# A change to a kernel

A Trainium2 kernel in raw Bass for eight cores. Each change is traced through the code before it is run; then its result is given, and at the end why.

## The inputs

From the reference program:

~~~python
D_MODEL = 1024
BATCH = 8
SEQ = 4096
DEPTH = 1
CHUNK = 64
POOL_WINDOWS = (2, 4, 8, 16)
N_POOL_GROUPS = len(POOL_WINDOWS)
POOL_WIDTH = D_MODEL // 2
POOL_GROUP_DIM = POOL_WIDTH // N_POOL_GROUPS
SSM_HEAD_DIM = 64
SSM_WIDTH = 3 * D_MODEL // 2
SSM_HEADS = SSM_WIDTH // SSM_HEAD_DIM
SSM_GROUPS = 4
SSM_STATE = 128
CONV_WIDTH = 4
MIX_WIDTH = POOL_WIDTH + SSM_WIDTH
CONV_CHANNELS = SSM_WIDTH + 2 * SSM_GROUPS * SSM_STATE
IN_PROJ_WIDTH = POOL_WIDTH + SSM_WIDTH + CONV_CHANNELS + SSM_HEADS
D_FF = 2816
FFN_RES_WEIGHT = 0.5
N_SUBLAYERS = 3
NORM_EPS = 1e-5
def setup_inputs(seed: int = 0) -> dict:
    key = jax.random.key(seed)
    ks = jax.random.split(key, 24)
    f32 = jnp.float32
    nrm = lambda k, shape, scale: jax.random.normal(k, shape, f32) * scale
    dt0 = jnp.exp(jax.random.uniform(ks[14], (DEPTH, SSM_HEADS), f32, np.log(1e-3), np.log(1e-1)))
    return {
        "x": nrm(ks[0], (BATCH, SEQ, D_MODEL), 1.0),
        "c": nrm(ks[1], (BATCH, D_MODEL), 1.0),
        "w_ada": nrm(ks[2], (DEPTH, D_MODEL, N_SUBLAYERS * 3 * D_MODEL), 0.5 * D_MODEL ** -0.5),
        "b_ada": nrm(ks[3], (DEPTH, N_SUBLAYERS * 3 * D_MODEL), 0.01),
        "norm_g": 1.0 + nrm(ks[4], (DEPTH, N_SUBLAYERS, D_MODEL), 0.02),
        "ffn1_in": nrm(ks[5], (DEPTH, D_MODEL, 2 * D_FF), D_MODEL ** -0.5),
        "ffn1_out": nrm(ks[6], (DEPTH, D_FF, D_MODEL), D_FF ** -0.5),
        "w_in": nrm(ks[7], (DEPTH, D_MODEL, IN_PROJ_WIDTH), D_MODEL ** -0.5),
        "w_pool": nrm(ks[8], (DEPTH, N_POOL_GROUPS, POOL_GROUP_DIM, POOL_GROUP_DIM), POOL_GROUP_DIM ** -0.5),
        "pool_scale": 1.0 + nrm(ks[9], (DEPTH, POOL_WIDTH), 0.02),
        "conv_w": nrm(ks[10], (DEPTH, CONV_WIDTH, CONV_CHANNELS), CONV_WIDTH ** -0.5),
        "conv_b": nrm(ks[11], (DEPTH, CONV_CHANNELS), 0.01),
        "dt_bias": dt0 + jnp.log(-jnp.expm1(-dt0)),
        "a_log": jnp.log(jax.random.uniform(ks[12], (DEPTH, SSM_HEADS), f32, 1.0, 16.0)),
        "d_skip": 1.0 + nrm(ks[13], (DEPTH, SSM_HEADS), 0.1),
        "ssm_norm_g": 1.0 + nrm(ks[15], (DEPTH, SSM_WIDTH), 0.02),
        "w_out": nrm(ks[16], (DEPTH, MIX_WIDTH, D_MODEL), MIX_WIDTH ** -0.5),
        "ffn2_in": nrm(ks[17], (DEPTH, D_MODEL, 2 * D_FF), D_MODEL ** -0.5),
        "ffn2_out": nrm(ks[18], (DEPTH, D_FF, D_MODEL), D_FF ** -0.5),
        "final_g": 1.0 + nrm(ks[19], (D_MODEL,), 0.02),
    }
~~~

## The kernel

This version passes the check below. Parts that the changes do not touch are left out, as marked.

~~~python
from contextlib import ExitStack
import numpy as np
import concourse.bass as bass
import concourse.mybir as mybir
from concourse.bass_utils import run_bass_kernel_spmd
F32 = mybir.dt.float32
BF16 = mybir.dt.bfloat16
AF = mybir.ActivationFunctionType
ALU = mybir.AluOpType
D = 1024
KC = 8
S = 4096
T = 512
MT = 4
DFF = 2816
NJ = 22
NH = 24
EPS = 1e-5
NT = 8
# ... lines 20 to 29 stand in the diff
        self.at = {k: (i + 1) * step for i, k in enumerate(keys)}
    def __getitem__(self, key):
        return self.at[key]
def ffn_in_steps(t, f):
    return [s for j in range(NJ) for s in (("a", t, f, j), ("b", t, f, j))]
def ffn_out_steps(t, f):
# ... lines 36 to 52 stand in the diff
    for name, off in reversed(ITEM_STEPS):
# ... lines 54 to 79 stand in the diff
            L.append(("ada", 8 + n // 3))
        if n == 38:
            L += [("adg", 0), ("adf", 1), ("wc",)]
        if s[0] == "o" and s[4] == 2:
            L.append(("sq", 0, 1, s[3]))
    L += [("x1",), ("nm", 0, 1)] + norm_apply(0, 1)
    for t in range(NT):
        groups = in_proj_steps(t)
        xq = x_steps(t + 1) if t + 1 < NT else []
        dts = [("d0", t), ("d1", t), ("d2", t), ("d3", t)]
        if t == 0:
# ... lines 91 to 132 stand in the diff
                extra.setdefault(46 + 2 * n, []).append(dts[n])
            for n, s in enumerate(ffn_in_steps(t - 1, 1) + ffn_out_steps(t - 1, 1)):
                L.append(s)
                if n < len(rest):
                    L += rest[n]
                L += extra.get(n, [])
                if t > 1 and s[0] == "o" and s[4] == 2:
                    L.append(("sq", t - 1, 3, s[3]))
        ft, ff = (t + 1, 0) if t + 1 < NT else (t - 1, 1)
        ffn = ffn_in_steps(ft, ff) + ffn_out_steps(ft, ff)
        ys = y_steps(t - 1) if 0 < t < NT - 1 else []
        for sl in range(max(NSLOTS, len(ffn))):
            if sl < len(ffn):
                s = ffn[sl]
                L.append(s)
                if s[0] == "o" and s[4] == 2:
                    L.append(("sq", ft, 1 if ff == 0 else 3, s[3]))
            if t == 0 and sl % 3 == 1 and sl // 3 < 16:
                L.append(("ada", 20 + sl // 3))
            if t == 0 and sl == 50:
                L += [("adg", 1), ("adf", 2), ("adg", 2)]
            if t == 1 and sl < 8:
                L.append(("sq", 0, 3, sl))
            if sl < NSLOTS:
                L += ssd_slot(t, sl)
            if 0 < t < NT - 1 and sl == (10 if t == 1 else 4):
                L.append(("fs", t - 1))
            if ys and sl >= 13 and sl % 6 == 1 and (sl - 13) // 6 < 8:
                L += ys[(sl - 13) // 6]
        if t == NT - 1:
            L.append(("fs", t - 1))
        nhs = norm_apply(t + 1, 1)
# ... lines 165 to 174 stand in the diff
    L += [("nm", t, 2)] + norm_apply(t, 2)
    ys = y_steps(t - 1)
    for n, s in enumerate(ffn_in_steps(t, 1)):
        L.append(s)
        if n % 5 == 4 and n // 5 < 8:
            L += ys[n // 5]
    for s in ffn_out_steps(t, 1):
        L.append(s)
        if s[4] == 2:
            L.append(("sq", t, 3, s[3]))
    L.append(("fs", t))
    for g in y_steps(t):
        L += g
    return L
def step_units(s):
    k = s[0]
    if k in ("a", "b"):
        return "F", [(k, s[2], s[3] // 2)]
    if k == "o":
        return "F", [("o", s[2], s[3] // 2, s[4])]
    if k == "up":
        return "M", [("up", s[2] // 2)]
    if k == "cv":
        return "M", [("cv", s[2] // 2)]
    if k == "z":
        return "M", [("z", s[2], 0), ("z", s[2], 1)]
    if k == "mo":
        return "M", [("mo", s[2] // 2, s[3])]
    if k == "ada":
        return "M", [("ada", s[1])]
    return None, []
def unit_rows(name):
    return 6 if name[0] == "o" and name[3] == 2 else 8
class Plan:
    def __init__(self):
        core = plan_steps()
        depth = {"F": RF, "M": RM}
        self.name = {"F": [], "M": []}
        self.unit = {}
        self.last_step = {}
        cur = {}
        for s in core:
            ring, names = step_units(s)
            for nm in names:
                inst = (ring, nm, s[1] if s[0] != "ada" else 0)
                if inst not in cur:
                    cur[inst] = len(self.name[ring])
                    self.name[ring].append(nm)
                self.unit.setdefault(s, []).append(cur[inst])
                self.last_step[ring, cur[inst]] = s
# ... lines 225 to 236 stand in the diff
        self.conv = {}
        self.first = {}
        for s in steps:
            if s[0] == "ld":
                nm = self.name[s[1]][s[2]]
                if (s[1], nm) not in self.first:
                    self.first[s[1], nm] = s[2]
                    self.conv[s[1], s[2]] = len(self.conv)
        self.conv_units = list(self.conv)
        done = steps.index(("cs", 1, 19))
        at = [steps.index(("ld",) + ru) for ru in self.conv_units]
        self.c_late = min(c for c in range(3, len(at)) if at[c - 3] > done)
        self.stage_buf = {}
        for c in range(len(self.conv_units)):
            for b in range(2):
                n = (2 * c + b) % 6
# ... lines 253 to 259 stand in the diff
            k = s[0]
            uses = []
            if k in ("a", "b", "y", "ada", "fs") or (k == "o" and s[4] == 0):
                uses = [(s, nf % 3)]
                nf += 1
            elif k in ("up", "cv", "z", "pl", "q", "nm", "d0", "d2") or (k == "mo" and s[3] == 0):
                uses = [(s, 3 + nm_ % 5)]
                nm_ += 1
            elif k in fixed:
                uses = [(s, fixed[k])]
            if k == "s1":
                uses.append((("yo",) + s[1:], 6))
            for key, b in uses:
                self.bank[key] = b
                self.before[key] = held.get(b)
                held[b] = key
        seen = {}
        self.stage_prev = {}
        for c in range(len(self.conv_units)):
            for b in range(2):
                self.stage_prev[c, b] = seen.get(self.stage_buf[c, b])
                seen[self.stage_buf[c, b]] = (c, b)
# ... lines 282 to 284 left out
        for s in steps:
            if s[0] == "sq" and s[3] == 0:
                self.acc_prev[s[1:3]] = acc
                acc = s[1:3]
            if s[0] in ("a", "nh"):
                self.th_prev[s] = th.get(s[3] % 2)
                th[s[3] % 2] = s
        nms = [s[1:] for s in steps if s[0] == "nm"]
        self.rstd_prev = {nms[i]: nms[i - 1] for i in range(1, len(nms))}
        self.sq_n = {s[1:]: n for n, s in enumerate([s for s in steps if s[0] == "sq" and s[3] > 0])}
        self.sq_list = [s[1:] for s in steps if s[0] == "sq" and s[3] > 0]
    def keys(self, kind, cond=None):
        return [s[1:] for s in self.steps if s[0] == kind and (cond is None or cond(s))]
def build_program():
    nc = bass.Bass("TRN2", target_bir_lowering=False, dynamic_dma_scratch_size=1024)
    P = Plan()
# ... lines 301 to 326 left out
    def unit_src(name):
# ... lines 328 to 333 left out
        if k == "mo":
            return wov[:, name[2] * 8:name[2] * 8 + 8, name[1] * 256:name[1] * 256 + 256]
        if k == "ada":
            return wav[:, :, name[1] * 256:name[1] * 256 + 256]
        if k == "up":
            o = name[1] * 256
        elif k == "cv":
# ... lines 341 to 344 left out
    with ExitStack() as st:
        sb = lambda name, shape, dt: st.enter_context(nc.sbuf_tensor("sb_" + name, shape, dt))
        def sig(name, keys, step=1):
            return Sig(st.enter_context(nc.semaphore("s_" + name)), keys, step)
        scr_dram = {}
        for ring in ("F", "M"):
            for name in dict.fromkeys(P.name[ring]):
                if name[0] != "ada":
# ... lines 353 to 379 left out
        xT = sb("xT", [128, 3, KC, T], F32)
        xin = sb("xin", [128, D], F32)
        xout = sb("xout", [128, 2, D], F32)
        hTf = sb("hTf", [128, KC, T], BF16)
        gT = sb("gT", [128, NJ, T], BF16)
        xbc = sb("xbc", [128, 20, T], BF16)
        ring = {"F": sb("ringF", [128, RF, 8, 256], BF16), "M": sb("ringM", [128, RM, 8, 256], BF16)}
        sz = sb("sz", [128, MT, 1536], BF16)
        ymP = sb("ymP", [128, 4, T], BF16)
        sqb = sb("sqb", [128, 2, T], F32)
        th = sb("th", [128, 2, T], F32)
        acc = sb("acc", [128, T], F32)
        rstd = sb("rstd", [128, T], F32)
        state = sb("state", [128, NH, 64], F32)
        state_bf = sb("state_bf", [128, NH, 64], BF16)
        dtc = sb("dtc", [128, 8, MT * NH], F32)
        mix = sb("mix", [128, 6720], F32)
        hTm = mix[:, 0:2048].bitcast(BF16).rearrange("p (k n) -> p k n", k=KC)
        raw = [mix[:, 2048 + 516 * i:2048 + 516 * i + 515] for i in range(2)]
        cacc = [mix[:, 3080 + 512 * i:3080 + 512 * (i + 1)] for i in range(2)]
        up = [mix[:, 4104 + 528 * i:4104 + 528 * (i + 1)] for i in range(2)]
# ... lines 401 to 411 left out
        PS = st.enter_context(nc.psum_tensor("PS", [128, 4096], F32))
        bank = lambda key, n=512: PS[:, P.bank[key] * 512:P.bank[key] * 512 + n]
# ... lines 414 to 423 left out
        dtr, dtv, av, csv, dec_out, cdec, dst_, dts = [dtc[:, i, :] for i in range(8)]
        m24 = lambda ap: ap.rearrange("p (m h) -> p m h", m=MT)
        hd = lambda ap, i: ap[:, (i // 4) * NH + (i % 4) * 6:(i // 4) * NH + (i % 4) * 6 + 6]
        bc6 = lambda ap: ap.unsqueeze(2).broadcast_to([128, 6, 64])
        flat = lambda ap: ap.rearrange("p h d -> p (h d)")
        p6 = lambda ap: ap.rearrange("p (h d) -> p h d", h=6)
        heads = lambda i: slice((i % 4) * 6, (i % 4) * 6 + 6)
        ck = lambda i: slice((i // 4) * 128, (i // 4) * 128 + 128)
        def wview(r, u):
            return ring[r][:, u % (RF if r == "F" else RM), :, :]
        def stage_view(c, b):
            n = P.stage_buf[c, b]
            if n < 2:
                v = xout[:, n, :]
            elif n < 6:
                v = xT[:, 2, 2 * (n - 2):2 * (n - 1), :].rearrange("p a b -> p (a b)")
            else:
                v = mix[:, 2048 + 1024 * (n - 6):3072 + 1024 * (n - 6)]
            return v.rearrange("p (a b) -> p a b", a=4)
        def x_rows(t, m):
            if t == 0:
                return xbc[:, 4 * m:4 * m + 4, :].rearrange("p a b -> p (a b)").bitcast(F32)
            if t == 1:
# ... lines 447 to 453 stand in the diff
        d_misc = sig("misc", range(10), 16)
        d_w = sig("w", range(3), 16)
        d_x01 = [[sig("x%d%d" % (t, m), [0], 16) for m in range(MT)] for t in range(2)]
        d_fg = sig("fg", [0], 16)
        d_x = sig("x", K("xl"), 16)
        d_out = [sig("out%d" % i, [k for k in K("ys") if k[1] % 2 == i], 16) for i in range(2)]
        d_ring = {}
        d_scr = {}
        for r, n in (("F", RF), ("M", RM)):
            lds = [s[2] for s in P.steps if s[0] == "ld" and s[1] == r]
            for i in range(n):
                d_ring[r, i] = sig("ring%s%d" % (r, i), [u for u in lds if u % n == i and (r, u) not in P.conv], 16)
                d_scr[r, i] = sig("scr%s%d" % (r, i), [u for u in lds if u % n == i and (r, u) in P.conv and P.name[r][u][0] != "ada"], 16)
        d_stg = [sig("stg%d" % i, [cb for cb in P.stage_buf if P.stage_buf[cb] == i], 16) for i in range(10)]
        p_vr = sig("p_vr", [1, 2])
        p_ada = sig("p_ada", K("ada"))
        p_q = sig("p_q", K("q"))
        p_nm = sig("p_nm", K("nm"))
        p_fs = sig("p_fs", K("fs"))
        p_y = sig("p_y", K("y"))
# ... lines 474 to 476 left out
        p_mo = sig("p_mo", K("mo"))
        p_up = sig("p_up", K("up"))
        p_cv = sig("p_cv", K("cv"))
        p_z = sig("p_z", K("z"))
        p_pl = sig("p_pl", K("pl"))
        p_dt = sig("p_dt", K("d0"))
        p_cs = sig("p_cs", K("d2"))
        p_T = sig("p_T", K("T"))
        p_s0 = sig("p_s0", K("s0"))
        p_s1 = sig("p_s1", K("s1"))
        p_yo = sig("p_yo", K("s1"))
        p_st = sig("p_st", K("st"))
        p_yd = sig("p_yd", K("yd"))
        p_yT = sig("p_yT", K("yT"))
        a_A = sig("a_A", [0])
        a_c = sig("a_c", [0])
        a_q = sig("a_q", K("q"))
        a_sq = sig("a_sq", K("sq"))
        a_h = sig("a_h", K("nh"))
        a_e = sig("a_e", K("a", lambda s: silu_by_exp(s[1], s[2])))
        a_ln = sig("a_ln", K("a", lambda s: silu_by_exp(s[1], s[2])))
        a_th = sig("a_th", [s[1:] for s in P.steps if s[0] == "b" and silu_by_exp(s[1], s[2]) or s[0] == "a" and not silu_by_exp(s[1], s[2])])
        a_nl = sig("a_nl", K("nm"))
        a_rs = sig("a_rs", K("nm"))
        a_yln = sig("a_yln", K("yn"))
        a_yrs = sig("a_yrs", K("yn"))
        a_fl = sig("a_fl", K("fs"))
        a_fs = sig("a_fs", K("fs"))
        a_up = sig("a_up", K("up"))
# ... lines 506 to 512 stand in the diff
        a_dec = sig("a_dec", K("d2"))
        a_dst = sig("a_dst", K("d3"))
        a_pxb = sig("a_pxb", K("T"))
        a_e0 = sig("a_e0", K("s0"))
        a_e1 = sig("a_e1", K("s1"))
        a_stb = sig("a_stb", K("sta"))
        a_ysq = sig("a_ysq", K("sq2"))
        a_yn = sig("a_yn", K("yn"))
        a_yT = sig("a_yT", K("yT"))
        v_id = sig("v_id", [0])
        v_vec = sig("v_vec", [1, 2])
        v_A = sig("v_A", [0])
        v_scb = sig("v_scb", [0])
        v_cast = sig("v_cast", range(len(conv_name)))
        v_ada = sig("v_ada", K("ada"))
        v_adf = sig("v_adf", K("adf"))
        v_adg = sig("v_adg", K("adg"))
        v_wc = sig("v_wc", [0])
        v_h = sig("v_h", K("nh"))
        v_w = sig("v_w", K("b", lambda s: silu_by_exp(s[1], s[2])))
        v_g = sig("v_g", K("b"))
        v_o = sig("v_o", K("o", lambda s: s[4] == 2))
        v_mo = sig("v_mo", K("mo", lambda s: s[3] == 1))
        v_cv = sig("v_cv", [k + (i,) for k in K("cv") for i in range(3)])
        v_pc = sig("v_pc", [(g, i) for g in range(4) for i in range(2)])
        v_pd = sig("v_pd", K("pd"))
# ... lines 539 to 543 left out
        v_smk = sig("v_smk", K("s0"))
        v_xd = sig("v_xd", K("s0"))
        v_xdd = sig("v_xdd", K("s0"))
        v_t1 = sig("v_t1", K("st"))
        v_sta = sig("v_sta", K("sta"))
        v_yt = sig("v_yt", K("yd"))
        v_y = sig("v_y", K("y"))
        g_z = sig("g_z", range(4))
        g_cast = sig("g_cast", [c for c in range(len(conv_name)) if by_pool(c, 0)])
        g_acc = sig("g_acc", K("sq", lambda s: s[3] > 0))
        g_halo = sig("g_halo", K("cv"))
        g_uh = sig("g_uh", K("pa"))
        g_ps = sig("g_ps", [k + (i,) for k in K("pa") for i in range(k[1] + 1)])
        g_uc = sig("g_uc", K("pd"))
        g_xsD = sig("g_xsD", K("s0"))
        g_M0 = sig("g_M0", K("s1"))
        g_cd = sig("g_cd", K("s1"))
        g_M1 = sig("g_M1", K("st"))
        g_ya = sig("g_ya", K("ya"))
        g_ym = sig("g_ym", K("ym"))
        def staged_done(e, c, b):
            if by_pool(c, b):
# ... lines 566 to 568 left out
        def unit_done(e, r, u):
# ... lines 570 to 576 left out
            elif s[0] == "mo":
                e.wait_ge(p_mo.sem, p_mo[s[1:]])
            elif s[0] == "up":
                e.wait_ge(p_up.sem, p_up[s[1:]])
            elif s[0] == "cv":
# ... lines 582 to 586 left out
        def slot_free(e, r, u):
            n = RF if r == "F" else RM
# ... lines 589 to 602 left out
        def th_free(e, key):
# ... lines 604 to 608 left out
            else:
                e.wait_ge(a_h.sem, a_h[prev[1:]])
        def sp_prog(e):
            def stage(c):
                name = conv_name[c]
                src = unit_src(name)
                for b in range(2):
# ... lines 616 to 618 left out
                    elif P.stage_buf[c, b] >= 6:
# ... lines 620 to 623 left out
                    sem = d_stg[P.stage_buf[c, b]].sem
                    e.dma_start(out=stage_view(c, b)[:, 0:rows, :], in_=src[:, 4 * b:4 * b + rows, :]).then_inc(sem, 16)
            def sp_load(r, u):
                name = P.name[r][u]
                n = RF if r == "F" else RM
                if (r, u) in P.conv:
                    c = P.conv[r, u]
                    if name[0] != "ada":
# ... lines 632 to 634 left out
                    if c + 3 < len(conv_name):
                        stage(c + 3)
                else:
                    u0 = P.first[r, name]
# ... lines 639 to 641 left out
            def sp_out(t, m):
                e.wait_ge(v_y.sem, v_y[t, m, 1])
                e.dma_start(out=out_d[t * T + m * 128:t * T + (m + 1) * 128, :], in_=xout[:, m % 2, :]).then_inc(d_out[m % 2].sem, 16)
# ... lines 645 to 658 left out
            for s in P.steps:
                k = s[0]
                if k == "ld":
# ... lines 662 to 664 left out
            for i in range(2):
                e.wait_ge(d_out[i].sem, d_out[i][NT - 1, 2 + i])
        def pe_prog(e):
            def unit(s, i=0):
                r = step_units(s)[0]
                u = P.unit[s][i]
                if (r, u) in P.conv:
                    c = P.conv[r, u]
                    e.wait_ge(v_cast.sem, v_cast[c])
                    if by_pool(c, 0):
                        e.wait_ge(g_cast.sem, g_cast[c])
                else:
                    n = RF if r == "F" else RM
                    e.wait_ge(d_ring[r, u % n].sem, d_ring[r, u % n][u])
                return u
            def bank_free(key):
# ... lines 681 to 692 left out
                elif k == "mo":
# ... lines 694 to 696 left out
                elif k == "ada":
                    e.wait_ge(v_ada.sem, v_ada[a])
                elif k == "fs":
                    e.wait_ge(a_fl.sem, a_fl[a])
                elif k == "up":
                    e.wait_ge(a_up.sem, a_up[a])
                elif k == "cv":
                    e.wait_ge(a_acc.sem, a_acc[a])
                elif k == "z":
                    e.wait_ge(a_z.sem, a_z[a])
                elif k == "pl":
# ... lines 708 to 710 left out
                elif k == "nm":
# ... lines 712 to 716 left out
                elif k == "T":
                    e.wait_ge(a_pxb.sem, a_pxb[a])
                    e.wait_ge(v_smk.sem, v_smk[a])
                elif k == "yT":
                    e.wait_ge(a_yT.sem, a_yT[a])
                elif k == "s0":
                    e.wait_ge(a_e0.sem, a_e0[a])
                elif k == "s1":
# ... lines 725 to 727 left out
                elif k == "st":
# ... lines 729 to 736 left out
            def pe_ada(s):
                u = unit(s)
                bank_free(s)
                for cb in range(2):
                    for kc in range(KC):
                        mm = e.matmul(bank(s)[:, cb:cb + 1], lhsT=wview("M", u)[:, kc, cb * 128:(cb + 1) * 128],
# ... lines 743 to 760 left out
            def pe_fs(s):
                e.wait_ge(g_acc.sem, g_acc[s[1], 3, 7])
                bank_free(s)
                for m in range(MT):
# ... lines 765 to 774 left out
            def pe_fm(s, r, u, q, h, norm=None):
                for kc in range(KC):
                    if norm:
                        e.wait_ge(a_h.sem, a_h[norm + (kc,)])
# ... lines 779 to 790 left out
            def pe_o(s):
                _, t, f, dc, p = s
                u = unit(s)
                first = ("o", t, f, dc, 0)
                if p == 0:
                    bank_free(first)
                n = 6 if p == 2 else 8
                for kk in range(n):
                    k = 8 * p + kk
                    if dc == 0:
                        e.wait_ge(v_g.sem, v_g[t, f, k])
                    mm = e.matmul(bank(first), lhsT=wview("F", u)[:, kk, (dc % 2) * 128:(dc % 2 + 1) * 128], rhs=gT[:, k, :],
                                  start=(k == 0), stop=(k == NJ - 1))
                mm.then_inc(p_o.sem, 1)
            def pe_up(s):
                _, t, g = s
                u = unit(s)
                bank_free(s)
                pe_fm(s, "M", u, g % 2, hTm, (t, 1) if g == 0 else None).then_inc(p_up.sem, 1)
            def pe_cv(s):
                u = unit(s)
                bank_free(s)
                pe_fm(s, "M", u, s[2] % 2, hTm).then_inc(p_cv.sem, 1)
            def pe_z(s):
                _, t, i, m = s
                u = unit(s, 0)
                unit(s, 1)
# ... lines 818 to 823 stand in the diff
            def pe_pl(s):
                _, t, g = s
                e.wait_ge(v_pd.sem, v_pd[t, g])
                bank_free(s)
                e.matmul(bank(s), lhsT=wpool[:, g, :], rhs=ymP[:, g, :], start=True, stop=True).then_inc(p_pl.sem, 1)
            def pe_d0(s):
                bank_free(s)
                for m in range(MT):
                    for kc in range(KC):
                        mm = e.matmul(bank(s)[:, m * NH:(m + 1) * NH], lhsT=hTm[:, kc, m * 128:(m + 1) * 128], rhs=dtw[:, kc, :],
                                      start=(kc == 0), stop=(kc == 7))
                mm.then_inc(p_dt.sem, 1)
            def pe_d2(s):
                e.wait_ge(v_av.sem, v_av[s[1:]])
                bank_free(s)
                e.matmul(bank(s)[:, 0:96], lhsT=tri, rhs=av, start=True, stop=True)
                e.matmul(bank(s)[:, 96:192], lhsT=ones, rhs=av, start=True, stop=True).then_inc(p_cs.sem, 1)
            def pe_T(s):
                _, t, i = s
                g = i % 4
                if i == 0:
# ... lines 845 to 892 left out
            def pe_mo(s):
                _, t, dc, p = s
                u = unit(s)
                first = ("mo", t, dc, 0)
                if p == 0:
                    bank_free(first)
# ... lines 899 to 901 left out
                for kk in range(8):
                    k = 8 * p + kk
                    rhs = ymP[:, k, :] if k < 4 else xbc[:, k - 4, :]
                    mm = e.matmul(bank(first), lhsT=wview("M", u)[:, kk, (dc % 2) * 128:(dc % 2 + 1) * 128], rhs=rhs,
                                  start=(k == 0), stop=(k == 15))
                mm.then_inc(p_mo.sem, 1)
            work = {"ada": pe_ada, "q": pe_q, "nm": pe_nm, "fs": pe_fs, "y": pe_y, "a": pe_a, "b": pe_b, "o": pe_o, "up": pe_up,
                    "cv": pe_cv, "z": pe_z, "pl": pe_pl, "d0": pe_d0, "d2": pe_d2, "T": pe_T, "s0": pe_s0, "s1": pe_s1,
                    "st": pe_st, "yd": pe_yd, "yT": pe_yT, "mo": pe_mo}
            pe_setup()
            for s in P.steps:
                if s[0] in work:
                    work[s[0]](s)
        def act_prog(e):
            def act_setup():
                for m in range(MT):
# ... lines 918 to 925 left out
                e.activation(out=sc_f[:], in_=c_fm, func=AF.Silu).then_inc(a_c.sem, 1)
            def act_q(s):
# ... lines 928 to 934 left out
            def act_xl(s):
# ... lines 936 to 942 left out
                e.dma_start(out=xin[:], in_=x_d[t * T + m * 128:t * T + (m + 1) * 128, :]).then_inc(d_x.sem, 16)
            def act_x1(s):
                e.wait_ge(p_o.sem, p_o[0, 0, 7, 2])
                for m in range(MT):
                    e.dma_start(out=x_rows(1, m), in_=x_d[T + m * 128:T + (m + 1) * 128, :]).then_inc(d_x01[1][m].sem, 16)
            def act_sq(s):
# ... lines 949 to 965 left out
            def act_nh(s):
# ... lines 967 to 969 left out
                e.activation(out=dst[:, kc, :], in_=th[:, kc % 2, :], func=AF.Identity,
                             bias=modc[:, n * 24 + kc:n * 24 + kc + 1]).then_inc(a_h.sem, 1)
            def act_a(s):
# ... lines 973 to 979 left out
                else:
                    e.activation(out=th[:, j % 2, :], in_=bank(s), func=AF.Silu).then_inc(a_th.sem, 1)
            def act_b(s):
# ... lines 983 to 986 left out
            def act_nm(s):
# ... lines 988 to 994 left out
            def act_fs(s):
# ... lines 996 to 1002 left out
            def act_up(s):
# ... lines 1004 to 1006 left out
                    e.wait_ge(v_pd.sem, v_pd[t, g - 2])
                    e.wait_ge(g_uc.sem, g_uc[t, g - 2])
                e.copy(out=up[g % 2][:, 16:528], in_=bank(s)).then_inc(a_up.sem, 1)
            def act_cv(s):
                _, t, n = s
                cc = CONV_ORDER[n]
                e.wait_ge(p_cv.sem, p_cv[t, n])
                if n >= 2:
                    e.wait_ge(v_cv.sem, v_cv[t, n - 2, 2])
                    e.wait_ge(g_halo.sem, g_halo[t, n - 2])
                e.copy(out=raw[n % 2][:, 3:515], in_=bank(s))
                if n >= 2:
                    e.wait_ge(a_xbc.sem, a_xbc[t, n - 2])
                e.activation(out=cacc[n % 2], in_=bank(s), func=AF.Identity, scale=convw_fm[:, 3, cc:cc + 1],
                             bias=convb_fm[:, cc:cc + 1]).then_inc(a_acc.sem, 1)
                if t == 0:
                    e.wait_ge(g_z.sem, g_z[3])
                else:
                    e.wait_ge(g_halo.sem, g_halo[t - 1, n])
                e.copy(out=raw[n % 2][:, 0:3], in_=halo[:, cc, :]).then_inc(a_raw.sem, 1)
            def act_cs(s):
# ... lines 1028 to 1037 stand in the diff
                e.copy(out=ymP[:, g, :], in_=bank(s)).then_inc(a_pl.sem, 1)
            def act_d1(s):
                t = s[1]
                e.wait_ge(v_dtr.sem, v_dtr[t,])
                e.activation(out=dtr, in_=dtr, func=AF.Exp).then_inc(a_dt1.sem, 1)
                e.wait_ge(a_dt1.sem, a_dt1[t,])
                e.activation(out=dtv, in_=dtr, func=AF.Ln, bias=1.0).then_inc(a_dt2.sem, 1)
            def act_d2(s):
                t = s[1]
                cs = PS[:, P.bank[s] * 512:P.bank[s] * 512 + 192]
                e.wait_ge(p_cs.sem, p_cs[t,])
                e.copy(out=csv, in_=cs[:, 0:96])
                e.activation(out=dec_out, in_=cs[:, 0:96], func=AF.Exp)
                e.activation(out=cdec, in_=cs[:, 96:192], func=AF.Exp).then_inc(a_dec.sem, 1)
            def act_d3(s):
                t = s[1]
                e.wait_ge(v_dst.sem, v_dst[t,])
                e.activation(out=dst_, in_=dst_, func=AF.Exp).then_inc(a_dst.sem, 1)
            def act_T(s):
                _, t, i = s
                e.wait_ge(p_T.sem, p_T[t, i])
# ... lines 1059 to 1079 left out
                _, t, i = s
                e.wait_ge(g_ym.sem, g_ym[t, i])
                if i >= 1:
                    e.wait_ge(a_ysq.sem, a_ysq[t, i - 1])
                e.activation(out=junk, in_=flat(yt[i % 3]), func=AF.Square, scale=float(1.0 / np.sqrt(384.0)),
                             accum_out=ss[:, i % 4:i % 4 + 1]).then_inc(a_ysq.sem, 1)
            def act_yn(s):
                _, t, i = s
                m, g = i // 4, i % 4
                e.wait_ge(a_ysq.sem, a_ysq[t, i])
                sq, r = ss[:, i % 4:i % 4 + 1], rs[:, i % 4:i % 4 + 1]
                e.activation(out=r, in_=sq, func=AF.Ln, bias=EPS).then_inc(a_yln.sem, 1)
                e.wait_ge(a_yln.sem, a_yln[t, i])
                e.activation(out=r, in_=r, func=AF.Exp, scale=-0.5).then_inc(a_yrs.sem, 1)
                e.wait_ge(a_yrs.sem, a_yrs[t, i])
                if m > 0:
                    e.wait_ge(p_yT.sem, p_yT[t, m - 1, (0, 1, 2, 2)[g]])
                e.activation(out=yn[:, g * 384:(g + 1) * 384], in_=flat(yt[i % 3]), func=AF.Identity,
                             scale=r).then_inc(a_yn.sem, 1)
            def act_yT(s):
                _, t, m, q = s
# ... lines 1101 to 1107 stand in the diff
            for s in P.steps:
                if s[0] in work:
                    work[s[0]](s)
        def dve_prog(e):
            def dve_setup():
                e.wait_ge(d_misc.sem, d_misc[9])
                e.tensor_copy(out=ident[:], in_=identf).then_inc(v_id.sem, 1)
                e.wait_ge(p_vr.sem, p_vr[1])
                e.tensor_copy(out=vecs1[:], in_=PS[:, 3072:3200]).then_inc(v_vec.sem, 1)
                e.wait_ge(p_vr.sem, p_vr[2])
                e.tensor_copy(out=vecs2[:], in_=PS[:, 3584:3676]).then_inc(v_vec.sem, 1)
                e.wait_ge(a_A.sem, a_A[0])
                e.tensor_scalar(out=A_bc[:], in0=A_bc[:], scalar1=-1.0, scalar2=None, op0=ALU.mult).then_inc(v_A.sem, 1)
                e.wait_ge(a_c.sem, a_c[0])
                e.tensor_copy(out=sc_b[:], in_=sc_f[:]).then_inc(v_scb.sem, 1)
            def dve_load(s):
                _, r, u = s
                if (r, u) not in P.conv:
                    return
                c = P.conv[r, u]
                name = conv_name[c]
                w = wview(r, u)
                slot_free(e, r, u)
                if name[0] == "mo":
                    for k in range(8):
                        row = name[2] * 8 + k
                        col = pscale_fm[:, row:row + 1] if row < 4 else ssmg_fm[:, row - 4:row - 3]
                        if k % 4 == 0:
                            e.wait_ge(d_stg[P.stage_buf[c, k // 4]].sem, d_stg[P.stage_buf[c, k // 4]][c, k // 4])
                        op = e.tensor_scalar(out=w[:, k, :], in0=stage_view(c, k // 4)[:, k % 4, :], scalar1=col, scalar2=None,
                                             op0=ALU.mult)
# ... lines 1139 to 1144 stand in the diff
                u = s[1]
                e.wait_ge(p_ada.sem, p_ada[u,])
                e.tensor_tensor(out=modc[:, 2 * u:2 * u + 2], in0=bank(s, 2), in1=bada_fm[:, 2 * u:2 * u + 2], op=ALU.add).then_inc(v_ada.sem, 1)
            def dve_wc(s):
                e.wait_ge(d_w.sem, d_w[2])
                e.tensor_copy(out=wpool[:].rearrange("p g c -> p (g c)"), in_=wp_f)
                e.tensor_copy(out=dtw[:].rearrange("p k h -> p (k h)"), in_=dtw_f).then_inc(v_wc.sem, 1)
            def dve_adg(s):
                n = s[1]
                e.wait_ge(v_ada.sem, v_ada[12 * n + 11,])
                e.tensor_scalar(out=gatec[:, n, :], in0=modc[:, n * 24 + 16:n * 24 + 24], scalar1=(0.5, 1.0, 0.5)[n], scalar2=None,
                                op0=ALU.mult).then_inc(v_adg.sem, 1)
            def dve_adf(s):
                n = s[1]
                e.wait_ge(v_ada.sem, v_ada[12 * n + 7,])
                e.scalar_tensor_tensor(out=gs[:, n, :], in0=modc[:, n * 24 + 8:n * 24 + 16], scalar=1.0, in1=ng_fm[:, n, :],
                                       op0=ALU.add, op1=ALU.mult).then_inc(v_adf.sem, 1)
            def dve_nh(s):
                _, t, n, kc = s
                if kc == 0:
                    e.wait_ge(a_rs.sem, a_rs[t, n])
# ... lines 1166 to 1189 left out
            def dve_mo(s):
# ... lines 1191 to 1197 left out
                e.scalar_tensor_tensor(out=xs, in0=bank(("mo", t, dc, 0)), scalar=gatec[:, 1, dc:dc + 1], in1=xs,
# ... lines 1199 to 1208 left out
            def dve_pd(s):
# ... lines 1210 to 1213 left out
                pl = e.scalar_tensor_tensor(out=ymP[:, g, :], in0=cur[:, 16:528], scalar=1.0 / w, in1=up[g % 2][:, 16:528],
                                            op0=ALU.mult, op1=ALU.subtract)
                if t == 0:
                    pl.then_inc(v_pc.sem, 1)
                    e.tensor_tensor(out=p16[:], in0=cur[:, 16:32], in1=invcnt[:, g * 16:(g + 1) * 16], op=ALU.mult).then_inc(v_pc.sem, 1)
                    e.wait_ge(v_pc.sem, v_pc[g, 1])
                    pl = e.tensor_tensor(out=ymP[:, g, 0:16], in0=p16[:], in1=up[g % 2][:, 16:32], op=ALU.subtract)
                pl.then_inc(v_pd.sem, 1)
            def dve_d0(s):
                e.wait_ge(p_dt.sem, p_dt[s[1:]])
                e.tensor_tensor(out=m24(dtr), in0=m24(bank(s, 96)), in1=dtb_bc[:].unsqueeze(1).broadcast_to([128, MT, NH]),
                                op=ALU.add).then_inc(v_dtr.sem, 1)
            def dve_d1(s):
                e.wait_ge(a_dt2.sem, a_dt2[s[1:]])
                e.tensor_tensor(out=m24(av), in0=m24(dtv), in1=A_bc[:].unsqueeze(1).broadcast_to([128, MT, NH]),
# ... lines 1229 to 1233 left out
            def dve_d3(s):
                e.wait_ge(a_dst.sem, a_dst[s[1:]])
                e.tensor_tensor(out=dts, in0=dst_, in1=dtv, op=ALU.mult).then_inc(v_dts.sem, 1)
# ... lines 1237 to 1245 left out
            def dve_s0(s):
                _, t, i = s
                b = PS[:, P.bank["T", t, i] * 512 + 256:P.bank["T", t, i] * 512 + 384]
# ... lines 1249 to 1262 left out
                e.tensor_tensor(out=xdd[i % 2], in0=px, in1=bc6(hd(dts, i)), op=ALU.mult).then_inc(v_xdd.sem, 1)
# ... lines 1264 to 1274 left out
            def dve_sta(s):
# ... lines 1276 to 1279 left out
                e.tensor_tensor(out=sg, in0=sg, in1=p6(bank(("st", t, i), 384)), op=ALU.add).then_inc(v_sta.sem, 1)
# ... lines 1281 to 1299 left out
            work = {"ld": dve_load, "ada": dve_ada, "adf": dve_adf, "adg": dve_adg, "wc": dve_wc, "nh": dve_nh, "b": dve_b, "o": dve_o,
                    "mo": dve_mo, "cv": dve_cv, "pd": dve_pd, "d0": dve_d0, "d1": dve_d1, "d2": dve_d2, "d3": dve_d3,
                    "rh": dve_rh, "s0": dve_s0, "st": dve_st, "sta": dve_sta, "yd": dve_yd,
                    "y": dve_y}
            dve_setup()
            for s in P.steps:
                if s[0] in work:
                    work[s[0]](s)
        def pool_prog(e):
# ... lines 1309 to 1313 left out
            def pool_load(s):
                _, r, u = s
                if (r, u) not in P.conv or not by_pool(P.conv[r, u], 0):
# ... lines 1317 to 1319 left out
                e.wait_ge(d_stg[P.stage_buf[c, 0]].sem, d_stg[P.stage_buf[c, 0]][c, 0])
                e.tensor_copy(out=wview(r, u)[:, 0:4, :], in_=stage_view(c, 0)).then_inc(g_cast.sem, 1)
# ... lines 1322 to 1333 left out
            def pool_pa(s):
# ... lines 1335 to 1339 left out
                e.tensor_copy(out=up[g % 2][:, 0:16], in_=uph[:, g, :]).then_inc(g_uh.sem, 1)
# ... lines 1341 to 1343 left out
                cur, w = up[g % 2], 1
# ... lines 1345 to 1351 left out
            def pool_pd(s):
                _, t, g = s
                e.tensor_copy(out=uph[:, g, :], in_=up[g % 2][:, 512:528]).then_inc(g_uc.sem, 1)
# ... lines 1355 to 1390 left out
            def pool_ym(s):
# ... lines 1392 to 1394 left out
                if i == 0:
                    e.wait_ge(a_z.sem, a_z[t, 2, 3])
                ytf = flat(yt[i % 3])
                e.tensor_tensor(out=ytf, in0=ytf, in1=sz[:, m, g * 384:(g + 1) * 384], op=ALU.mult).then_inc(g_ym.sem, 1)
            work = {"ld": pool_load, "sq": pool_sq, "cv": pool_cv, "pa": pool_pa, "pd": pool_pd, "s0": pool_s0, "s1": pool_s1,
                    "st": pool_st, "ya": pool_ya, "ym": pool_ym}
            pool_setup()
            for s in P.steps:
                if s[0] in work:
                    work[s[0]](s)
# ... lines 1405 to 1411 left out
def make_consts():
# ... lines 1413 to 1419 left out
    for gi, w in enumerate((2, 4, 8, 16)):
# ... lines 1421 to 1450 left out
~~~

## The check

Each version is built for the chip and then run in the instruction-level simulator with its race detector on. The run must end, and the outputs must be finite and agree with the reference within bounds. A version can fail by a data race, a semaphore race, a deadlock, NaN or inf, wrong values, a read of memory that it has not written, or a refusal by the build. The simulator fills memory that was never written with NaN and refuses most reads of bytes that still belong to an earlier tile. The race detector takes semaphore waits and drains, with what follows from them, as order. Queue order serves between TensorE's matmuls and transposes, except in the row-tile case below; on another engine it does not order a compute instruction's write after an earlier compute instruction's read, whatever the distance. It also counts as data races, when nothing orders them, two engines on one PSUM bank and 32-partition quadrant, reads included; two matmuls from different row tiles of one tiling mode into one bank and quadrant; and two Pool instructions in which different Q7 cores both read or both write the same 16 partitions, the cores being counted from each operand's start partition. A wait on an engine's compute instruction covers its earlier compute instructions. Most reads of SBUF or PSUM bytes last written under another tensor's name are refused, padding included.

## Change 1, to the kernel above

~~~diff
--- before.py
+++ after.py
@@ -20,10 +20,11 @@
 NI = 16
 RF = 5
 RM = 4
+HEAD = 9
 CONV_ORDER = tuple(range(12, 20)) + tuple(range(0, 12))
 ITEM_STEPS = (("rh", 0), ("T", 1), ("s0", 2), ("s1", 3), ("st", 4), ("sta", 5), ("yd", 6), ("ya", 7), ("ym", 8),
               ("sq2", 9), ("yn", 10))
-NSLOTS = 60
+NSLOTS = 64
 class Sig:
     def __init__(self, sem, keys, step=1):
         self.sem = sem
@@ -36,17 +37,31 @@
     return [("o", t, f, dc, p) for dc in range(KC) for p in range(3)]
 def silu_by_exp(t, f):
     return f == 0 or t == NT - 2
-def in_proj_steps(t):
-    pool_after = {1: [("pd", t, 0), ("pa", t, 1)], 3: [("pd", t, 1)], 4: [("pl", t, 0)], 5: [("pl", t, 1)],
-                  6: [("pd", t, 2), ("pa", t, 3)], 9: [("pl", t, 2)], 11: [("pd", t, 3)], 14: [("pl", t, 3)]}
+def z_steps(t, i):
+    return [[("z", t, i, m)] for m in range(MT)]
+def conv_steps(t):
+    after = {1: [("pd", t, 0), ("pa", t, 1)], 3: [("pd", t, 1)], 6: [("pd", t, 2), ("pa", t, 3)], 9: [("pl", t, 0)],
+             10: [("pl", t, 1)], 11: [("pd", t, 3)], 12: [("pl", t, 2)], 17: [("pl", t, 3)]}
     out = [[("up", t, 0)], [("up", t, 1), ("pa", t, 0)]]
     for n in range(20):
-        out.append([("cv", t, n)] + ([("cs", t, n - 1)] if n > 0 else []) + pool_after.get(n, []))
+        out.append([("cv", t, n)] + ([("cs", t, n - 1)] if n > 0 else []) + after.get(n, []))
         if n == 3:
             out += [[("up", t, 2)], [("up", t, 3), ("pa", t, 2)]]
-    for i in range(3):
-        for m in range(MT):
-            out.append([("z", t, i, m)] + ([("cs", t, 19)] if (i, m) == (0, 0) else []))
+    return out
+def in_proj_steps(t):
+    z = [z_steps(t, i) for i in range(3)]
+    if t < NT - 1:
+        gate = z[0] + z[1] + z[2]
+        for n in range(12):
+            gate[min(n + 2, 11)].append(("zs",) + gate[n][0][1:])
+        out = gate + conv_steps(t)
+    else:
+        for g in z:
+            for n in range(4):
+                g[n].append(("zs",) + g[n][0][1:])
+        c = conv_steps(t)
+        out = c[:12] + z[0] + c[12:16] + z[1] + c[16:20] + z[2] + c[20:]
+    out[-1].append(("cs", t, 19))
     return out
 def ssd_slot(t, sl):
     out = []
@@ -54,26 +69,23 @@
         if sl >= off and (sl - off) % 3 == 0 and (sl - off) // 3 < NI:
             out.append((name, t, (sl - off) // 3))
     for m in range(MT):
-        for q, off in enumerate((20, 21, 23)):
+        for q, off in enumerate((21, 24, 27)):
             if sl == 12 * m + off:
                 out.append(("yT", t, m, q))
     return out
 def x_steps(t):
     if t == 1:
         return [("q", t, m, hf) for m in range(MT) for hf in range(2)]
-    return [s for m in range(MT) for s in (("xl", t, m), ("q", t, m, 0), ("q", t, m, 1))]
+    return [s for m in range(MT) for s in (("xl", t, m), ("xw",), ("q", t, m, 0), ("q", t, m, 1))]
 def norm_apply(t, s):
     return [("nh", t, s, kc) for kc in range(KC)]
 def y_steps(t):
     return [[("y", t, m, h)] + ([("ys", t, m)] if h == 1 else []) for m in range(MT) for h in range(2)]
 def plan_steps():
     L = []
-    q0 = [("q", 0, m, hf) for m in range(MT) for hf in range(2)]
-    for u in range(8):
-        L += [("ada", u)] + q0[2 * u:2 * u + 2]
-        if u >= 4:
-            L += [("sq", 0, 0, 2 * (u - 4)), ("sq", 0, 0, 2 * (u - 4) + 1)]
-    L += [("nm", 0, 0), ("adf", 0)] + norm_apply(0, 0)
+    L += [("q", 0, m, hf) for m in range(MT) for hf in range(2)] + [("sq", 0, 0, kc) for kc in range(KC)]
+    L += [("ada", u) for u in range(5)] + [("nm", 0, 0)] + [("ada", u) for u in range(5, 8)]
+    L += [("adf", 0)] + norm_apply(0, 0)
     for n, s in enumerate(ffn_in_steps(0, 0) + ffn_out_steps(0, 0)):
         L.append(s)
         if n % 3 == 2 and n // 3 < 12:
@@ -91,42 +103,42 @@
             for n, g in enumerate(groups):
                 L += g
                 L += xq[n - 1:n] if 0 < n <= 8 else []
-                if n in (2, 4, 6, 8):
-                    L.append(dts[n // 2 - 1])
-                if 11 <= n < 19:
-                    L.append(("sq", 1, 0, n - 11))
-                if n == 20:
+                if 9 <= n < 17:
+                    L.append(("sq", 1, 0, n - 9))
+                if n == 18:
                     L.append(("nm", 1, 0))
-                if 22 <= n < 30:
-                    L.append(("nh", 1, 0, n - 22))
+                if 20 <= n < 28:
+                    L.append(("nh", 1, 0, n - 20))
+                if n in (29, 31, 33, 35):
+                    L.append(dts[n // 2 - 14])
         elif t == NT - 1:
             nhs = norm_apply(t - 1, 2)
             for n, g in enumerate(groups):
                 L += g
-                if n == 0:
+                if n == 2:
                     L.append(("nm", t - 1, 2))
-                if 1 <= n < 9:
-                    L.append(nhs[n - 1])
-                if n in (12, 14, 16, 18):
-                    L.append(dts[n // 2 - 6])
+                if n >= 20 and n % 2 == 0:
+                    L.append(nhs[n // 2 - 10])
+                if n in (24, 26, 28, 30):
+                    L.append(dts[n // 2 - 12])
         else:
-            head = groups[:8]
+            head = groups[:HEAD]
             nhs = norm_apply(t - 1, 2)
             for n, g in enumerate(head):
-                L += g
-                if n == 0:
-                    L.append(("nm", t - 1, 2))
-                if n >= 1:
+                if n == 2:
+                    L += g[:1] + [("nm", t - 1, 2)] + nhs[:2] + g[1:]
+                else:
+                    L += g
+                if 3 <= n < 9:
                     L.append(nhs[n - 1])
-            L.append(nhs[7])
-            rest = groups[8:]
+            rest = groups[HEAD:]
             first = 36 if t == 1 else 20
             extra = {}
             for n, s in enumerate(xq):
                 extra.setdefault(first + n, []).append(s)
             if xq:
                 for kc in range(KC):
-                    extra.setdefault(first + 13 + kc // 2 if t == 1 else first + 16 + kc, []).append(("sq", t + 1, 0, kc))
+                    extra.setdefault(first + 15 + kc // 2 if t == 1 else first + 16 + kc, []).append(("sq", t + 1, 0, kc))
                     extra.setdefault((59 if t == 1 else 47) + kc, []).append(("nh", t + 1, 0, kc))
                 extra.setdefault(57 if t == 1 else 45, []).append(("nm", t + 1, 0))
             for n in range(4):
@@ -165,10 +177,10 @@
         for n, (dc, p) in enumerate([(dc, p) for dc in range(KC) for p in range(2)]):
             L.append(("mo", t, dc, p))
             if t + 1 < NT:
-                if n == 1:
+                if n == 2:
                     L.append(("nm", t + 1, 1))
-                if 3 <= n < 11:
-                    L.append(nhs[n - 3])
+                if 4 <= n < 12:
+                    L.append(nhs[n - 4])
             if p == 1:
                 L.append(("sq", t, 2, dc))
     t = NT - 1
@@ -225,12 +237,14 @@
         ends = {}
         for (ring, u), s in self.last_step.items():
             ends.setdefault(s, []).append((ring, u))
-        steps = [("ld", "M", u) for u in range(RM)]
+        steps = []
         for s in core:
             steps.append(s)
             for ring, u in sorted(ends.get(s, [])):
                 if u + depth[ring] < len(self.name[ring]):
                     steps.append(("ld", ring, u + depth[ring]))
+            if s == ("sq", 0, 0, 7):
+                steps += [("ld", "M", u) for u in range(RM)]
             if s == ("ada", 3):
                 steps += [("ld", "F", u) for u in range(RF)]
         self.steps = steps
@@ -253,7 +267,7 @@
                 self.stage_buf[c, b] = n + 4 if c >= self.c_late and n >= 2 else n
         self.bank = {}
         self.before = {}
-        fixed = {"T": 4, "yT": 4, "s0": 3, "s1": 3, "yd": 5, "st": 7}
+        fixed = {"T": 4, "yT": 4, "s0": 3, "s1": 7, "yd": 5, "st": 5}
         held = {}
         nf = nm_ = 0
         for s in steps:
@@ -447,7 +461,7 @@
                 return gT[:, 4 * m:4 * m + 4, :].rearrange("p a b -> p (a b)").bitcast(F32)
             return xin[:]
         conv_name = [P.name[r][u] for r, u in P.conv_units]
-        by_pool = lambda c, b: b == 0 and conv_name[c][0] != "mo"
+        by_pool = lambda c, b: b == 0 and conv_name[c][0] != "mo" and c >= 8
         LASTC = len(conv_name) - 1
         tiles = range(NT)
         K = P.keys
@@ -506,7 +520,7 @@
         a_acc = sig("a_acc", K("cv"))
         a_raw = sig("a_raw", K("cv"))
         a_xbc = sig("a_xbc", K("cs"))
-        a_z = sig("a_z", K("z"))
+        a_z = sig("a_z", K("zs"))
         a_pl = sig("a_pl", K("pl"))
         a_dt1 = sig("a_dt1", K("d1"))
         a_dt2 = sig("a_dt2", K("d1"))
@@ -818,6 +832,8 @@
                 n = u % RM
                 bank_free(s)
                 for kc in range(KC):
+                    if (i, m) == (0, 0):
+                        e.wait_ge(a_h.sem, a_h[t, 1, kc])
                     mm = e.matmul(bank(s).rearrange("p (a b) -> p a b", a=2), lhsT=hTm[:, kc, m * 128:(m + 1) * 128],
                                   rhs=ring["M"][:, n:n + 2, kc, :], start=(kc == 0), stop=(kc == 7))
                 mm.then_inc(p_z.sem, 1)
@@ -1028,10 +1044,10 @@
                 _, t, n = s
                 e.wait_ge(v_cv.sem, v_cv[t, n, 2])
                 e.activation(out=xbc[:, CONV_ORDER[n], :], in_=cacc[n % 2], func=AF.Silu).then_inc(a_xbc.sem, 1)
-            def act_z(s):
+            def act_zs(s):
                 _, t, i, m = s
                 e.wait_ge(p_z.sem, p_z[t, i, m])
-                e.activation(out=sz[:, m, i * 512:(i + 1) * 512], in_=bank(s), func=AF.Silu).then_inc(a_z.sem, 1)
+                e.activation(out=sz[:, m, i * 512:(i + 1) * 512], in_=bank(("z", t, i, m)), func=AF.Silu).then_inc(a_z.sem, 1)
             def act_pl(s):
                 _, t, g = s
                 e.wait_ge(p_pl.sem, p_pl[t, g])
@@ -1101,7 +1117,7 @@
                 e.wait_ge(p_yT.sem, p_yT[t, m, q])
                 e.copy(out=xbc[:, 4 * q:4 * q + 4, m * 128:(m + 1) * 128],
                        in_=bank_bf(s).rearrange("p (k n) -> p k n", k=4)).then_inc(a_yT.sem, 1)
-            work = {"xl": act_xl, "x1": act_x1, "q": act_q, "sq": act_sq, "nm": act_nm, "fs": act_fs, "nh": act_nh, "a": act_a, "b": act_b, "up": act_up, "cv": act_cv, "cs": act_cs, "z": act_z,
+            work = {"xl": act_xl, "x1": act_x1, "q": act_q, "sq": act_sq, "nm": act_nm, "fs": act_fs, "nh": act_nh, "a": act_a, "b": act_b, "up": act_up, "cv": act_cv, "cs": act_cs, "zs": act_zs,
                     "pl": act_pl, "d1": act_d1, "d2": act_d2, "d3": act_d3, "T": act_T, "s0": act_s0, "s1": act_s1,
                     "sta": act_sta, "sq2": act_sq2, "yn": act_yn, "yT": act_yT}
             act_setup()
@@ -1139,6 +1155,9 @@
                     op.then_inc(v_cast.sem, 1)
                 else:
                     rows = unit_rows(name) - 4
+                    if not by_pool(c, 0):
+                        e.wait_ge(d_stg[P.stage_buf[c, 0]].sem, d_stg[P.stage_buf[c, 0]][c, 0])
+                        e.tensor_copy(out=w[:, 0:4, :], in_=stage_view(c, 0))
                     e.wait_ge(d_stg[P.stage_buf[c, 1]].sem, d_stg[P.stage_buf[c, 1]][c, 1])
                     e.tensor_copy(out=w[:, 4:4 + rows, :], in_=stage_view(c, 1)[:, 0:rows, :]).then_inc(v_cast.sem, 1)
             def dve_ada(s):
~~~

### Trace

1. The diff, in order.
 - HEAD=9 is added and NSLOTS goes from 60 to 64.
 - The gate projection `z` moves ahead of the convolution for t<7 and is spread through it for t=7. Its activation becomes a separate step `zs`. `pl` moves later.
 - `yT` offsets become 21, 24, 27.
 - `x_steps` gains `("xw",)`.
 - The prologue runs all `q` and `sq` before `ada`, and the M `ld` steps follow `("sq",0,0,7)`.
 - Positions of nm, nh, sq and the d-steps shift. `nm(t+1,1)` goes from n==1 to n==2 in the mo loop.
 - PSUM banks: s1 3→7, st 7→5.
 - `by_pool` needs c>=8, and DVE casts half 0 otherwise.
 - `a_z` is keyed by `zs`; `pe_z` waits a_h; `act_z` becomes `act_zs`.

2. `zs` bookkeeping. Does each z get one zs, with the right key? `gate[min(n+2,11)].append(("zs",) + gate[n][0][1:])`: n=0 lands in group 2, n=5 in group 7, and n=9,10,11 in group 11. Element 0 stays the z tuple, so there are 12 zs, each (t,i,m). `bank(("z", t, i, m))` exists because Plan assigns banks to z, and `bank_free` waits `a_z[a]` with the same triple. For t=7 each group gets its own zs. The keys agree.

3. Bank rotation over 3..7 with lagged zs. At t=0 the uses run z0,z1,q0,z2,q1,z3,q2. z3 needs z0's bank, and zs0 sits in group 2, before z3. q2 needs z1's, and zs1 is in group 3 before q2. Later, z10 (use 18) needs use 13, z7, whose zs is in group 9; up0 (20) needs z8, zs in group 10. In the mid tiles z4 reuses z0's bank after nm took a turn, and zs0 is in group 2. No wait points forward in the plan.

4. Contiguous slots for z, `ring["M"][:, n:n+2]`, n=u%4. Before tile 0 there are 20 ada units, so z has 20, 22, 24. Tile 0 then has 6+2+10 units, 16 ada and 8 mo, so tile 1 starts at 62: n=2, 0, 2. Each later tile holds 26 units, which keeps starts even. In t=7, `c[:12]` holds up pair, 2 cv, up pair, 2 cv = 6 units, and each following slice of four holds 2. n is always 0 or 2, so n:n+2 fits.

5. hTm before z. `e.wait_ge(a_h.sem, a_h[t, 1, kc])` for (0,0) stands before each matmul, and later PE readers follow on the same queue. For t=7, up comes first with its own norm waits. The sz rewrite by zs of tile t follows ACT's `sq2` waits on every `g_ym[t-1,i]`, so Pool's earlier reads are ordered.

6. Does moving z first remove cover for cs 19, now that a_z no longer follows it? `pool_ym` uses a_z only for sz. The first item's waits in `pe_T` are left out; the printed lines show nothing resting on a_z for xbc.

7. mo loop: at n=1 `sq(t,2,0)` is appended, and at n=2 nm(t+1,1). Formerly nm came first; does acc get overwritten before PE sums it? Plan records `acc_prev[(t,2)] = (t+1,1)`, so the table names exactly this reader. The wait in `act_sq` is left out. With a wait on p_nm, ACT stops until PE runs mo(1,0) and nm; those need g_acc[t+1,1,7], and M banks released by earlier DVE/ACT work, none behind ACT's sq. That gives no cycle, and acc is preserved. nh at n=4..11 still completes eight.

8. SSD banks. s0 alone has 3, s1 7, yo 6, T/yT 4, st/yd 5. In bank 5, st(i) at slot 4+3i, sta at 5+3i, yd at 6+3i, st(i+1) at 7+3i: each use precedes its successor and evacuation steps sit between. `before` is computed from `held`, so `bank_free` follows the new map. Branches for st and yd are partly unseen, but are keyed by kind, not bank number.

9. yT at 12m+21, +24, +27; last is 63 < 64, so it is emitted. yn of chunk m+1 lies at 22, 25, 28, 31 (+12m) and waits q (0,1,2,2), planned at 21, 24, 27, 27: each earlier. yn for chunk m ends at 19+12m. In bank 4, T at 19, s0 at 20, yT at 21, T at 22: v_smk and a_yT are planned in time.

10. Steps 16 long with xw. No work table has `xw` and `step_units` returns an empty list, so it only spaces. t=1: q ends at 51, sq 51..54 (appended after q), nm 57, nh 59..66 < 68. t>1: 20..35, sq 36..43, nm 45, sq(t-1,3,0) at 46. t=0: q at 1..8, sq 9..16, nm 18, nh 20..27, d-steps 29..35 index 0..3. t=7: nhs 20..34 index 0..7, d 24..30 index 0..3.

11. c_late. In tile 1, cs(1,19) follows ffn step 26. Loads come at steps 27, 30, 31, so c_late-1 is cast at 31, before q of tile 2 at 36 overwrites xT[:,2]. A wait there cannot form a cycle.

12. Casts. For c<8 DVE waits d_stg half 0, copies rows 0..3, then half 1 with `v_cast`. `staged_done`, `g_cast` keys and `unit` all consult by_pool, and mo already took the non-pool path. The increment on the second copy covers the first.

13. Prologue. q uses now fall on banks 6 and 7 (fourth and fifth q), where DVE reads `PS[:, 3072:3200]` and `PS[:, 3584:3676]`. Formerly ada's v_cast wait preceded q. Is that read still ordered? `pe_ada` prints no v_scb wait before its matmul, though v_scb exists for PE's sake, and DVE increments it after both copies; the natural place is `pe_setup`, which is left out. A wait there covers the copies. This stays open on unseen lines.
 M loads still precede ada 0, and adf 0 follows ada 7.

14. Weighing: no printed line yields a failure. The riskiest accesses are the first q writes on banks 6 and 7, resting on a setup wait, and acc in the mo loop, resting on acc_prev. The lines that close the visible changes are the a_h wait in `pe_z` and the a_z release. The forecast is a pass, with a PSUM race as the main alternative.

Verdict before the run: it passes the check (chance of passing: 70 in 100).

### Result

The version passed the check. It also gave the right result on a Trainium2 chip.

## Why change 1 passed

A near version read memory that it had not written, or went out of bounds:

~~~text
RuntimeError: Attempt to read data for sbuf tensor sb_mix (id: 44) accessed memory that's uninitialized
~~~

From that version to this one:

~~~diff
--- before.py
+++ after.py
@@ -833,4 +833,6 @@
                 bank_free(s)
                 for kc in range(KC):
+                    if (i, m) == (0, 0):
+                        e.wait_ge(a_h.sem, a_h[t, 1, kc])
                     mm = e.matmul(bank(s).rearrange("p (a b) -> p a b", a=2), lhsT=hTm[:, kc, m * 128:(m + 1) * 128],
                                   rhs=ring["M"][:, n:n + 2, kc, :], start=(kc == 0), stop=(kc == 7))
~~~

For t<7, `out = gate + conv_steps(t)` makes ("z", t, 0, 0) the first reader of `hTm`. Previously `pe_up` with g==0 came first, and its `(t, 1) if g == 0 else None` gave the waits on `a_h`. That wait now comes after all twelve z steps on the PE queue, so it cannot protect them.

`pe_z` carries its own: for `(i, m) == (0, 0)` it runs `e.wait_ge(a_h.sem, a_h[t, 1, kc])` before each of the eight matmuls. `act_nh` raises `a_h` on the instruction that writes the normalised slice. The later z, up, cv and d0 matmuls follow on the same queue. At t=7 up comes first, so the new wait repeats one already taken.

The near version differs only by those two lines. Its message names `sb_mix`, and `hTm` is `mix[:, 0:2048]`. The message names no instruction; the read is likely z (0,0,0) at t=0, before `nh` of (0, 1) had written. In later tiles no printed wait would order the read of the last slices after the new write; that case was not run.

The check states that a wait on an engine's compute instruction covers its earlier compute instructions. The message shows that, without the two lines, the remaining waits did not order PE's read after the write.

The trace in hindsight. Step 5 decided it: it found z first and closed it with the `a_h` wait, which the near version's failure confirms.

Step 11 is false in one number: "before q of tile 2 at 36". `x_steps(2)` starts with xl at 36 and xw at 37, so the first q is at 38. The cast at 31 still precedes it.

Step 13 left open whether DVE's copies out of banks 6 and 7 precede the fourth and fifth q; the deciding setup lines are left out. The pass settles that, with the race detector on, no unordered access was reported there. Steps 6, 7 and 8 also rested partly on left-out waits in `pe_T`, `act_sq` and `bank_free`; the pass settles those for the simulator. The correct result on the chip was observed separately.

To carry over. When a reorder makes a different step the first reader of a buffer, check that the producer's wait stands in that step, since the old first reader's wait now comes later on the queue.
